# A change to a kernel

A Trainium2 kernel in Tile. Each change is traced through the code before it is run; then its result is given, and at the end why.

## The inputs

From the reference program:

~~~python
D_MODEL = 2048
BATCH = 1
SEQ = 512
DEPTH = 1
CONV_WIDTH = D_MODEL // 2
CONV_K = 3
HEAD_DIM = 128
ATTN_WIDTH = D_MODEL // 2
N_HEADS = ATTN_WIDTH // HEAD_DIM
D_FF = 4 * D_MODEL
BLOCK_Q = 128
EPS = 1e-6
SPLIT_SIZES = (CONV_WIDTH, CONV_WIDTH, CONV_WIDTH,
               ATTN_WIDTH, ATTN_WIDTH, ATTN_WIDTH,
               N_HEADS, D_MODEL, D_MODEL)
IN_COLS = sum(SPLIT_SIZES)
SPLIT_POINTS = tuple(int(v) for v in np.cumsum(SPLIT_SIZES)[:-1])
kernel_name = "hybrid_conv_fox_gated_block"
_drawn_inputs = setup_inputs
def setup_inputs(seed: int = 0) -> dict:
    key = jax.random.key(seed)
    ks = jax.random.split(key, 14)
    nrm = jax.random.normal
    x = nrm(ks[0], (BATCH, SEQ, D_MODEL), jnp.float32)
    g_mix = 1.0 + 0.02 * nrm(ks[1], (DEPTH, D_MODEL), jnp.float32)
    w_in = nrm(ks[2], (DEPTH, D_MODEL, IN_COLS), jnp.float32) * D_MODEL ** -0.5
    b_f = 2.0 + 0.5 * nrm(ks[3], (DEPTH, N_HEADS), jnp.float32)
    b_gate = 0.02 * nrm(ks[4], (DEPTH, 2 * D_MODEL), jnp.float32)
    conv_w = nrm(ks[5], (DEPTH, CONV_K, CONV_WIDTH), jnp.float32) * CONV_K ** -0.5
    w_conv_out = nrm(ks[6], (DEPTH, CONV_WIDTH, D_MODEL), jnp.float32) * CONV_WIDTH ** -0.5
    w_attn_out = nrm(ks[7], (DEPTH, ATTN_WIDTH, D_MODEL), jnp.float32) * ATTN_WIDTH ** -0.5
    w_mix_out = nrm(ks[8], (DEPTH, D_MODEL, D_MODEL), jnp.float32) * D_MODEL ** -0.5
    g_mlp = 1.0 + 0.02 * nrm(ks[9], (DEPTH, D_MODEL), jnp.float32)
    w_ff1 = nrm(ks[10], (DEPTH, D_MODEL, D_FF), jnp.float32) * D_MODEL ** -0.5
    w_ff2 = nrm(ks[11], (DEPTH, D_FF, D_MODEL), jnp.float32) * D_FF ** -0.5
    g_final = 1.0 + 0.02 * nrm(ks[12], (D_MODEL,), jnp.float32)
    return {"x": x, "g_mix": g_mix, "w_in": w_in, "b_f": b_f, "b_gate": b_gate,
            "conv_w": conv_w, "w_conv_out": w_conv_out, "w_attn_out": w_attn_out,
            "w_mix_out": w_mix_out, "g_mlp": g_mlp, "w_ff1": w_ff1, "w_ff2": w_ff2,
            "g_final": g_final}
def setup_inputs(seed=0):
    import zlib
    import numpy as np
    out = dict(_drawn_inputs(seed))
    spreads = {}
    factors = {'g_mix': 2.867, 'b_gate': 8.0, 'g_mlp': 11.716, 'g_final': 8.474}
    for name, (base, spread) in spreads.items():
        noise = np.random.default_rng([zlib.crc32(name.encode()), seed]).standard_normal(out[name].shape)
        drawn = base * np.exp(spread * noise) if base else spread * noise
        out[name] = __import__('jax').numpy.asarray(drawn.astype(out[name].dtype))
    for name, factor in factors.items():
        out[name] = (out[name] * factor).astype(out[name].dtype)
    return out
~~~

## The kernel

This version passes the check below. Parts that the changes do not touch are left out, as marked.

~~~python
from contextlib import ExitStack
import concourse.bass as bass
import concourse.tile as tile
from concourse import mybir
from concourse._compat import with_exitstack
from concourse.masks import make_identity
F32 = mybir.dt.float32
F32R = mybir.dt.float32r
BF16 = mybir.dt.bfloat16
AF = mybir.ActivationFunctionType
ALU = mybir.AluOpType
AX = mybir.AxisListType
P = 128
S = 512
D = 2048
KT = D // P
NT = S // P
HS = S // 2
CW = D // 2
CT = CW // P
AW = D // 2
NH = AW // P
# ... lines 23 to 26 left out
COL_AV = 3 * CW + 2 * AW
COL_F = COL_AV + AW
COL_GC = COL_F + NH
COL_GA = COL_GC + D
VW = AW // 4
V1W = (AW // 2 + NH) // 2
QSCALE = float(P) ** -0.5
WBUF, SHIFT, PAD = 33 * 64, 16, 16
# ... lines 35 to 39 left out
def tile_hybrid_block(ctx: ExitStack, tc, x, g_mix, w_in, b_f, b_gate, conv_w, w_conv_out,
# ... lines 41 to 43 left out
    w_in, w_conv_out, w_attn_out, w_mix_out = w_in[0], w_conv_out[0], w_attn_out[0], w_mix_out[0]
    w_ff1, w_ff2 = w_ff1[0], w_ff2[0]
    const = ctx.enter_context(tc.tile_pool(name="const", bufs=1))
    stat = ctx.enter_context(tc.tile_pool(name="stat", bufs=2))
    main = ctx.enter_context(tc.tile_pool(name="main", bufs=1))
    pp = ExitStack()
    psum = pp.enter_context(tc.tile_pool(name="psum", bufs=1, space=bass.MemoryType.PSUM, reuse_waits="tile"))
    dram = ctx.enter_context(tc.tile_pool(name="dram", bufs=1, space=bass.MemoryType.DRAM))
    def phase(name):
        return tc.tile_pool(name=name, bufs=1, reuse_waits="tile")
    def bank(i, name):
        return psum.tile([P, S], F32, tag=f"p{i}", name=name)
    def pair(i, dt, name):
        return main.tile([P, 2, D], dt, tag=f"t{i}", name=name)
    def otile(shape, name, dt=F32):
        return main.tile(shape, dt, tag="o", name=name, bufs=5)
    v_d = dram.tile([NT, P, AW], F32, name="v_d")
    kq_d = dram.tile([2, NH, P, S], F32, name="kq_d")
    z_d = dram.tile([3, CT, P, S], F32, name="z_d")
    g_d = dram.tile([2, KT, P, S], F32, name="g_d")
    y_d = dram.tile([CT, P, S], F32, name="y_d")
    a_d = dram.tile([CT, P, S], F32, name="a_d")
# ... lines 66 to 70 left out
    ident = const.tile([P, P], F32, name="ident")
# ... lines 72 to 74 left out
    NV = 4 * KT + 3 * CT
    cols = const.tile([P, NV], F32, name="cols")
    bf = const.tile([P, NH], F32, name="bf")
    fl = const.tile([P, NT, NH], F32, name="fl")
    gmixT, gmlpT = cols[:, 0:KT], cols[:, KT:2 * KT]
    bgT = cols[:, 2 * KT:4 * KT]
    cwT = cols[:, 4 * KT:]
    def split(src, hi, lo):
        nc.scalar.activation(out=hi, in_=src, func=AF.Copy)
        nc.vector.tensor_tensor(out=lo, in0=src, in1=hi.bitcast(F32), op=ALU.subtract)
    def sub(out, a, b):
        nc.vector.tensor_tensor(out=out, in0=a, in1=b, op=ALU.subtract)
    def add(out, a, b):
        nc.vector.tensor_tensor(out=out, in0=a, in1=b, op=ALU.add)
    def parts(shape, at=0):
        q, w = shape[1:]
        return tuple(main.tile([P, WBUF], F32R, tag=tag, name=tag, bufs=2)[:, at:at + q * w]
                     .rearrange("p (q c) -> p q c", q=q) for tag in ("th", "tl"))
    otile([P, 2, V1W], "lay")
    for i in range(4):
        main.tile([P, KT // 2, V1W], F32, tag=f"x{i}", name="lay")
# ... lines 96 to 101 left out
    def mm_cols(ps, Sx, hi, lo, first, extra=None, late=0):
        ps = ps[0].rearrange("p (j s) -> p j s", j=2)
        nq = hi.shape[1]
        for qs in (range(nq - late), range(nq - late, nq)):
# ... lines 106 to 120 left out
    def mm_rows(ps, Sx, hi, lo, first):
        nq, w = hi.shape[1], hi.shape[2]
        nb = Sx(0)[0].shape[-1] // P
        outs = [ps[b][:, :w] if len(ps) == nb else ps[0][:, b * w:(b + 1) * w] for b in range(nb)]
        blocks = [slice(b * P, (b + 1) * P) for b in range(nb)]
        for part in range(2):
            for q in range(nq):
                Sh, Sl = Sx(q)
                if part == 0:
                    for b, (o, ts) in enumerate(zip(outs, blocks)):
                        begin = first and q == 0 and (b == 0 or len(ps) == nb)
                        nc.tensor.matmul(o, Sh[:, ts], hi[:, q, :], start=begin, stop=False, skip_group_check=True)
                    for o, ts in zip(outs, blocks):
                        nc.tensor.matmul(o, Sl[:, ts], hi[:, q, :], start=False, stop=False, skip_group_check=True)
                else:
                    for o, ts in zip(outs, blocks):
                        nc.tensor.matmul(o, Sh[:, ts], lo[:, q, :], start=False, stop=q == nq - 1,
                                         skip_group_check=True)
    def mm_blocks(ps, Sx, hi, lo, first):
        for b, o in enumerate(ps):
            ts = slice(b * P, (b + 1) * P)
            mm_rows((o,), lambda q: tuple(e[:, ts] for e in Sx(q)), hi, lo, first)
    def moving(t):
        return lambda q: (t[:, 0, q, :], t[:, 1, q, :])
    free = [0, 1, 2, 3]
# ... lines 146 to 168 stand in the diff
                last.evict()
            if old:
                old.finish()
            for work in self.todo.pop(self.n, ()):
                work()
            if cur:
                cur.go()
            self.cur = p
            self.n += 1
        def end(self):
            while self.cur or self.last or self.old:
                self.step()
    pipe = Pipe()
    class Product:
        def __init__(self, mm, ps, first, move, src, shape, shift, extra=None):
            self.mm, self.ps, self.first, self.move, self.src = mm, ps, first, move, src
            self.shape, self.shift, self.more = shape, shift, extra if isinstance(extra, tuple) else (extra,) if extra else ()
            self.hi, self.evict, self.finish = None, lambda: None, lambda: None
        def high(self):
            self.hi, self.lo = parts(self.shape, self.shift)
            nc.scalar.activation(out=self.hi, in_=self.src, func=AF.Copy)
        def split(self):
            if self.hi is None:
                self.high()
            sub(self.lo, self.src, self.hi.bitcast(F32))
        def go(self):
            self.mm(self.ps(), self.move, self.hi, self.lo, self.first, *self.more)
    class Group:
        order = ((0, 0), (1, 0), (1, 1), (0, 1))
        def __init__(self, view, c1, c2, w, ST, mm, banks, put, scale=1.0, extra={}):
            self.extra = extra
            self.view, self.cs, self.w, self.ST, self.mm, self.banks = view, (c1, c2), w, ST, mm, banks
            self.put, self.scale, self.at, self.X, self.A = put, scale, {}, {}, {}
        def load(self, i, j):
# ... lines 203 to 205 left out
            src = self.view[:, c:c + self.w].rearrange("(q two p) c -> two p q c", two=2, p=P)
# ... lines 207 to 214 left out
        def product(self, n, ij, which, first):
            return Product(self.mm, self.acc(which), first, self.ST(n), self.X[ij], [P, KT // 2, self.w],
                           SHIFT if self.w == HS else 0, self.extra.get(n))
        def snap(self, which, scale=1.0):
            s, ps = otile([P, 2, self.w], "o"), self.A[which]
            if len(ps) == 1:
                nc.scalar.activation(out=s, in_=ps[0][:, :2 * self.w].rearrange("p (b c) -> p b c", b=2), func=AF.Copy,
                                     scale=scale)
            else:
                for b in range(2):
                    nc.scalar.activation(out=s[:, b, :], in_=ps[b][:, :self.w], func=AF.Copy, scale=scale)
            return s
        def plus(self, s, which, scale=1.0):
            ps = self.A[which]
# ... lines 229 to 231 left out
                pairs = [(s[:, b, :], ps[b][:, :self.w]) for b in range(2)]
            for o, p in pairs:
                if scale == 1.0:
                    add(o, p, o)
                else:
                    nc.vector.scalar_tensor_tensor(out=o, in0=p, scalar=scale, in1=o, op0=ALU.mult, op1=ALU.add)
        def done(self, *ij):
            free.append(self.at.pop(ij))
            self.X.pop(ij)
        def begin(self, keep=False, late=False):
            r = self.r = {}
            for ij in ((0, 0), (1, 0)):
                if ij not in self.at:
                    self.load(*ij)
            p = self.product("A11", (0, 0), "a", True)
# ... lines 247 to 253 stand in the diff
            if keep and not late:
                for ij in ((1, 1), (0, 1)):
                    if ij not in self.at:
                        self.load(*ij)
                self.turns = self.turned()
            else:
                self.turns = None
            pipe.step(p, after=next(self.turns) if self.turns else None)
            if not keep:
                self.done(0, 0)
                self.done(1, 0)
        def turned(self, two=False):
            x00, x01, x10, x11 = (self.X[ij] for ij in ((0, 0), (0, 1), (1, 0), (1, 1)))
            def both():
                sub(x01, x11, x01)
                add(x00, x00, x01)
            if two:
                yield both
            else:
                yield lambda: sub(x01, x11, x01)
                yield lambda: add(x00, x00, x01)
            yield lambda: sub(x10, x10, x00)
            yield lambda: sub(x11, x11, x00)
            yield None
            yield None
        def rest(self, ahead=None, hook=lambda n: None):
            r = self.r
            for ij in ((1, 1), (0, 1), (0, 0), (1, 0)):
                if ij not in self.at:
                    self.load(*ij)
            turns = self.turns or self.turned(True)
            def fetch():
                if ahead:
                    ahead.load(*ahead.order[len(ahead.at)])
            def s3():
                r["d1"] = self.snap("d", self.scale)
            def s2():
                r["s2"] = self.snap("a")
            def s1():
                r["s4"] = self.snap("a", self.scale)
                add(r["d1"], r["d1"], r["s4"])
                self.plus(r["s4"], "c", self.scale)
# ... lines 296 to 302 stand in the diff
            pipe.step(p, after=next(turns))
            hook("S3")
            self.done(0, 1)
# ... lines 306 to 316 stand in the diff
            fetch()
# ... lines 318 to 324 stand in the diff
    def chain(groups, ahead=None, hook=lambda n: None):
        for g, after in zip(groups, groups[1:] + [None]):
            if "a" not in g.A:
                g.begin(True)
            g.rest(*((after,) if after else (ahead, hook)))
    def manual():
        E = mybir.EngineType
        return tc.manual_schedule(engines={E.PE, E.DVE, E.Activation, E.Pool, E.SP})
    def eights(t, w=S):
        return tuple(t[:, e].rearrange("p (k s) -> p k s", s=w) for e in range(2))
    def wchunk(view, k0, c0, slot):
        raw = main.tile([P, 4, S], F32, tag=f"x{slot}", name="raw")
        nc.sync.dma_start(out=raw, in_=view[k0 * P:(k0 + 4) * P, c0:c0 + S].rearrange("(q p) c -> p q c", p=P))
        hi, lo = parts([P, 4, S])
        split(raw, hi, lo)
        return hi, lo
    turns = [0]
    def slot(slots):
        turns[0] += 1
        return slots[turns[0] % len(slots)]
    def gemm_t(view, kt, c0, act, banks, consume, slots=(0, 3, 2)):
        ps = [bank(i, "pt") for i in banks]
        for k0 in range(0, kt, 4):
            hi, lo = wchunk(view, k0, c0, slot(slots))
# ... lines 349 to 357 left out
        nc.tensor.matmul(ps, xh, hi, start=first, stop=False)
        nc.tensor.matmul(ps, xh, lo, start=False, stop=False)
        nc.tensor.matmul(ps, xl, hi, start=False, stop=last)
    def gemm_n(view, kt, c0, act, banks, consume, toks=range(NT), slots=(0, 3, 2), between={}):
        ps = {t: bank(i, "pn") for t, i in zip(toks, banks)}
        for k0 in range(0, kt, 4):
            hi, lo = wchunk(view, k0, c0, slot(slots))
            for q in range(4):
                k = k0 + q
                A = {t: act(k, t) for t in toks}
# ... lines 368 to 381 left out
    class Quarters:
        def __init__(self, ph, gT):
            self.gT = gT
            self.ST = {}
            for n in ("A11", "A12"):
                self.tiles(n)
            self.h1 = self.quad(pair(PLACE["S1"], F32, "h1"))
            self.h2 = self.quad(ph.tile([P, 2, D], F32, tag="h", name="h2"))
            self.H = {(0, 0): self.h1[:, 1], (1, 0): self.h1[:, 0], (0, 1): self.h2[:, 1], (1, 1): self.h2[:, 0]}
        def moving(self, n):
# ... lines 392 to 396 left out
        def put(self, n, src, ts=slice(0, HS)):
            split(src[:, :, ts], self.ST[n][:, 0, :, ts], self.ST[n][:, 1, :, ts])
        def block(self, xt, part, t):
# ... lines 400 to 403 left out
            for c in range(4):
                pt = bank(6 + c % 2, "ptr")
# ... lines 406 to 431 left out
    for t in range(NT):
# ... lines 433 to 437 left out
        if t == 0:
            rows = main.tile([NV, P], F32, tag="x3", name="rows")
            r0 = 0
            for src, n in ((g_mix[0], KT), (g_mlp[0], KT), (b_gate[0], 2 * KT)):
                nc.scalar.dma_start(out=rows[r0:r0 + n, :], in_=src.rearrange("(k p) -> k p", p=P))
                r0 += n
            nc.scalar.dma_start(out=rows[r0:r0 + 3 * CT, :], in_=conv_w[0].rearrange("j (k p) -> (j k) p", p=P))
            nc.scalar.dma_start(out=bf, in_=b_f.to_broadcast([P, NH]))
            pv = bank(7, "pv")
            nc.tensor.transpose(pv[:, :NV], rows, ident[:NV, :NV])
            nc.vector.tensor_copy(cols, pv[:, :NV])
    ss1 = const.tile([P, NT, 5], F32, name="ss1")
    nc.vector.memset(ss1[:, :, 4:5], EPS)
    Q1 = Quarters(px, gmixT)
    junk = pair(6, F32, "junk")[:, 1]
    def squares(t):
        for i in range(4):
            square_part(xin[t][:, i * S:(i + 1) * S], ss1[:, t, i:i + 1], junk[:, i * S:(i + 1) * S])
    for t in (0, 1):
        squares(t)
        Q1.block(xin[t], ss1[:, t, :], t)
    for t in (2, 3):
        squares(t)
    Q1.tiles("A22")
    for t in (2, 3):
        Q1.block(xin[t], ss1[:, t, :], t)
    def store_v(c0, w):
# ... lines 465 to 477 stand in the diff
    gV0 = Group(w_in, COL_AV, COL_AV + VW, VW, Q1.moving, mm_rows, ((4,), (3,), (6,), (7,)), store_v(0, VW))
    def kq(hp, banks):
        return Group(w_in, COL_K + hp * HS, COL_Q + hp * HS, HS, Q1.moving, mm_cols, banks, store_kq(hp), QSCALE,
                     extra={"S3": "first"})
    def steady(n):
        return ((2 + n % 2,), (3 - n % 2,), (0,), (1,))
# ... lines 484 to 522 stand in the diff
    nc.gpsimd.memset(maskb, 0.0)
    nc.gpsimd.affine_select(out=maskb, in_=maskb, compare_op=ALU.is_ge, fill=NEG, base=0,
# ... lines 525 to 639 stand in the diff
    M = {}
    M[0, 0], M[0, 1], M[1, 0] = (eights(pair(i, F32R, "m"), HS) for i in (4, 5, 6))
    M[1, 1] = eights(pc_.tile([P, 2, D], F32R, tag="h", name="m"), HS)
    for c in range(4):
        held = main.tile([P, 4, S], F32, tag="x1", name="held")
        def gate(k, j, c=c):
            t = otile([P, S], "gt")
            nc.sync.dma_start(out=t, in_=g_d[k, 4 * c + j])
            return t
        def cons_cv(j, ps, held=held, gate=gate):
            g = gate(0, j)
            nc.vector.tensor_tensor(out=held[:, j, :], in0=ps, in1=g, op=ALU.mult)
        def cons_at(j, ps, held=held, gate=gate, c=c):
            g = gate(1, j)
            nc.vector.tensor_tensor(out=g, in0=ps, in1=g, op=ALU.mult)
            add(g, g, held[:, j, :])
            k = 4 * c + j
            for p in range(2):
                hi, lo = M[p, k // 8]
                split(g[:, p * HS:(p + 1) * HS], hi[:, k % 8, :], lo[:, k % 8, :])
        gemm_t(w_conv_out, CT, c * S, yact, range(4), cons_cv)
        gemm_t(w_attn_out, CT, c * S, aact, range(4, 8), cons_at)
    ss2 = const.tile([P, NT, 5], F32, name="ss2")
# ... lines 663 to 669 left out
    def mact(k, t):
        hi, lo = M[t // 2, k // 8]
# ... lines 672 to 683 left out
    class Blocks:
        def __init__(self):
            self.T, self.at, self.F = {}, {}, {}
            for k, names in enumerate((("A11", "A12"), ("S4", "S3"), ("S2", "A22"))):
                self.piece(k, [(n, c) for n in names for c in (0, 1)])
            self.piece(3, [("S1", 0), ("S1", 1), ("A22", 2), ("A22", 3)])
# ... lines 690 to 694 left out
        def moving(self, n):
# ... lines 696 to 699 left out
        def put(self, name, c, src):
            k, e = self.at[name, c]
            split(src, self.T[k][:, e, 0], self.T[k][:, e, 1])
# ... lines 703 to 716 left out
        def split_banks(self, c):
            for par, name in enumerate(("A11", "A12")):
                k, e = self.at[name, c]
                for q, pt in enumerate(self.F[0, c]):
                    hi, lo = (self.T[k][:, e, h, q, :] for h in range(2))
# ... lines 722 to 728 left out
        def sums(self, c, rest=None):
# ... lines 730 to 754 left out
    def first(c):
        Q2.turn(0, c)
        Q2.gained(0, c)
        Q2.split_first(c)
    def second(c):
        Q2.turn(1, c)
        Q2.gained(1, c)
    gemm_n(w_mix_out, KT, S, mact, (4, 5, 0, 1), add_into(1), between={0: lambda: first(0), 1: lambda: second(0),
                                                                       2: lambda: Q2.sums(0)})
# ... lines 764 to 782 left out
    common, turned = const.tile([P, 1], F32, name="common"), const.tile([P, NT], F32, name="turned")
# ... lines 784 to 789 left out
        pt = bank(5, "mean")
# ... lines 791 to 796 left out
        nc.vector.reciprocal(out=back, in_=common)
# ... lines 798 to 801 left out
        quarters, at = {}, {}
# ... lines 803 to 825 left out
        def put(i, j, v):
            nc.scalar.activation(out=v, in_=v, func=AF.Relu, scale=common)
            quarters[i, j] = v
            if (i, j) == (0, 0):
                c = pf.tile([P, 2, HS], F32, tag="c", name="c")
                square(v, c)
                held.append(c)
            elif j == 0 or ((0, 1) in quarters and (1, 1) in quarters):
                for n, work in zip(SUMS[j], (sums, store)):
                    pipe.fill(n + LATER * (j == 1 and g == DFF // S - 1), lambda work=work: work(j))
# ... lines 836 to 863 left out
    kept, x1, late, begun = {}, {}, {}, set()
# ... lines 865 to 880 left out
    class Unit:
        order = ((0, 0), (1, 0), (0, 1), (1, 1))
        def __init__(self, seg, cg):
            self.seg, self.cg, self.at, self.X, self.A, self.u = seg, cg, {}, {}, {}, None
            self.end = seg == NSEG - 1
            self.final = self.end and cg == 1
        def load(self, i, j):
# ... lines 888 to 890 left out
            src = w_ff2[self.seg * 1024:(self.seg + 1) * 1024, c:c + S].rearrange("(q two p) c -> two p q c", two=2, p=P)
# ... lines 892 to 904 left out
        def product(self, n, src, which, first, *outs):
            p = Product(mm_blocks if self.final and n == "S4" else mm_rows, self.acc(which), first,
                        lambda q: sums_of[self.seg][n](q), src, [P, 4, S], 0)
            def evict():
                for i, j, end in outs:
                    for e in range(2):
                        self.into(i, j, e, which, end and self.end)
            p.evict = evict
            return p
        def into(self, i, j, e, which, end):
# ... lines 915 to 924 left out
            if end and c < 2:
                pipe.fill(8 if which == "b" else 4, lambda: self.gain(t, c))
        def gain(self, t, c):
            xs = x1[t][:, c * S:(c + 1) * S]
            nc.vector.tensor_tensor(out=xs, in0=xs, in1=late["gf"][:, c * S:(c + 1) * S], op=ALU.mult)
        def minus(self, o, a, b):
            return lambda: sub(o, a, b)
        def run(self, ahead, hook):
            X, u, begin = self.X, self.u, self.seg == 0
            last = ahead.final
            order = ((0, 0), (0, 1), (1, 1), (1, 0)) if last else ((0, 0), (0, 1), (1, 0), (1, 1))
            def fetch():
                ahead.load(*order[len(ahead.at)])
            if u is None:
                pipe.step(self.product("A11", X[0, 0], "a", True, (0, 0, False)),
                          after=self.minus(X[0, 0], X[0, 1], X[0, 0]))
                t1 = X[0, 0]
            else:
                pipe.step(self.product("A11", X[0, 0], "a", True, (0, 0, False)))
                t1 = u[:, 1]
                self.done(0, 0)
                fetch()
            hook("A11")
            if u is None:
                u = main.tile([P, 2, 4, S], F32, tag="t5", name="t2")
            pipe.step(self.product("A12", X[1, 0], "b", begin, *(((0, 0, True),) if self.end else ())),
                      after=self.minus(u[:, 0], X[1, 1], t1))
            pipe.step(self.product("S2", u[:, 0], "a", False, (1, 0, False)), self.minus(X[0, 1], X[1, 1], X[0, 1]))
            hook("S2")
            pipe.step(self.product("S3", X[0, 1], "d", True, (1, 1, False)), self.minus(u[:, 0], X[1, 0], u[:, 0]))
            self.done(1, 0)
            fetch()
            self.done(0, 1)
            fetch()
            pipe.step(self.product("S1", t1, "a", False, (1, 1, True)))
            if self.u is None:
                self.done(0, 0)
                fetch()
            hook("S1")
            pipe.step(self.product("A22", u[:, 0], "d", False, (1, 0, True)))
            pipe.step(self.product("S4", X[1, 1], "a", False, (0, 1, True)),
                      self.minus(u[:, 1], ahead.X[0, 1], ahead.X[0, 0]))
            self.done(1, 1)
            fetch()
            hook("S4")
            ahead.u = u
        def close(self):
            X, u = self.X, self.u
            pipe.step(self.product("A11", X[0, 0], "a", True, (0, 0, False)), self.minus(X[0, 1], X[1, 1], X[0, 1]))
            pipe.step(self.product("S3", X[0, 1], "d", True, (1, 1, False)), self.minus(u[:, 0], X[1, 1], u[:, 1]))
            pipe.step(self.product("S2", u[:, 0], "a", False, (1, 0, False)),
                      self.minus(X[0, 1], X[1, 0], u[:, 0]))
            pipe.step(self.product("A22", X[0, 1], "d", False, (1, 0, True)))
            pipe.step(self.product("S1", u[:, 1], "a", False, (1, 1, True)))
            pipe.step(self.product("A12", X[1, 0], "b", False, (0, 0, True)))
            low = []
            def early(p):
# ... lines 982 to 1007 left out
    def during(unit):
        seg, cg = unit.seg, unit.cg
        def hook(n):
            if n == "A11" and (seg, cg) == (0, 0):
                places()
            if cg == 0 and n == ("A11" if seg else "S1"):
                load_sums(seg, 3)
            if n == "S2" and (seg, cg) == (0, 0):
                load_sums(0, 2)
            if n == "S2" and 1 <= seg <= 4:
                work = residual((2 * seg + cg) % 2, (2 * seg + cg - 2) // 2)
                pipe.fill(2, work)
            if n == "S4" and (seg, cg) == (0, 1):
                load_gain()
            if cg == 1 and n != "A11":
                load_sums(seg + 1, ("S2", "S1", "S4").index(n))
        return hook
# ... lines 1025 to 1036 left out
        def at(n):
            if n == "S4":
                mean.append(mean_of_rows())
                for work in behind:
                    work()
            elif n == "S3":
                factors(mean[0])
# ... lines 1044 to 1053 left out
def kernel(**inputs):
# ... lines 1055 to 1061 left out
    for name in _INS:
        a = _np.ascontiguousarray(inputs[name])
        arrays[f"in_{name}_dram"] = a
        args.append(nc.dram_tensor(f"in_{name}_dram", a.shape, _mybir.dt.from_np(a.dtype), kind="ExternalInput").ap())
    for i, (shape, dtype) in enumerate(_OUTS):
        dt = _mybir.dt.from_np(_np.dtype(dtype))
        args.append(nc.dram_tensor(f"out_{i}_dram", shape, dt, kind="ExternalOutput").ap())
# ... lines 1069 to 1073 left out
~~~

## The check

Each version is built for the chip and then run in the instruction-level simulator with its race detector on. The run must end, and the outputs must be finite and agree with the reference within bounds. A version can fail by a data race, a semaphore race, a deadlock, NaN or inf, wrong values, a read of memory that it has not written, or a refusal by the build. The simulator fills memory that was never written with NaN and refuses most reads of bytes that still belong to an earlier tile. Tile gives a tile its slot at its first write; tiles of one tag take their slots in the order in which the code first writes them, while other ready work may be reordered; a deadlock over slots is found when the kernel is built.

## Change 1, to the kernel above

~~~diff
--- before.py
+++ after.py
@@ -146,23 +146,29 @@
     class Pipe:
         def __init__(self):
             self.cur = self.last = self.old = None
-            self.todo, self.n = {}, 0
+            self.todo, self.n, self.visits = {}, 0, []
         def fill(self, wait, work):
             self.todo.setdefault(self.n + wait, []).append(work)
         def drain(self):
             for n in sorted(self.todo):
                 for work in self.todo.pop(n):
                     work()
-        def step(self, p=None, sub=None, after=None, early=None):
+        def step(self, p=None, sub=None, after=None, early=None, guest=False):
             last, cur, old = self.last, self.cur, self.old
             self.last, self.old = cur, last
             if early:
                 last.evict()
                 early(p)
+            visit = self.visits.pop(0) if guest and self.visits else None
+            if visit:
+                p.high()
+                visit.first()
             if sub:
                 sub()
             if p:
                 p.split()
+            if visit:
+                visit.second()
             if after:
                 after()
             if last and not early:
@@ -247,7 +253,7 @@
             def evict():
                 r["s1"] = self.snap("a")
             p.evict = evict
-            pipe.step(p)
+            pipe.step(p, guest=True)
             p = self.product("A12", (1, 0), "b", True)
             p.evict = lambda: self.plus(r["s1"], "b")
             p.finish = lambda: self.put(0, 0, r["s1"])
@@ -296,7 +302,7 @@
             def put1():
                 self.put(1, 1, r["d1"])
                 self.put(0, 1, r["s4"])
-            pipe.step(self.product("S4", (1, 1), "c", True), after=next(turns))
+            pipe.step(self.product("S4", (1, 1), "c", True), after=next(turns), guest=True)
             hook("S4")
             p = self.product("S3", (0, 1), "d", True)
             p.evict = s3
@@ -306,11 +312,11 @@
             fetch()
             p = self.product("S2", (0, 0), "a", False)
             p.evict = s2
-            pipe.step(p, after=next(turns))
+            pipe.step(p, after=next(turns), guest=True)
             hook("S2")
             p = self.product("A22", (1, 0), "d", False)
             p.evict, p.finish = lambda: self.plus(r["s2"], "d"), lambda: self.put(1, 0, r["s2"])
-            pipe.step(p, after=next(turns))
+            pipe.step(p, after=next(turns), guest=True)
             self.done(0, 0)
             fetch()
             self.done(1, 0)
@@ -318,7 +324,7 @@
             hook("A22")
             p = self.product("S1", (1, 1), "a", False)
             p.evict, p.finish = s1, put1
-            pipe.step(p)
+            pipe.step(p, guest=True)
             self.done(1, 1)
             fetch()
             hook("S1")
@@ -465,13 +471,13 @@
         def put(i, j, v):
             c = c0 + j * w
             n = min(w, AW - c)
-            nc.sync.dma_start(out=v_d[2 * i:2 * i + 2, :, c:c + n].rearrange("t p c -> p t c"), in_=v[:, :, :n])
+            nc.gpsimd.dma_start(out=v_d[2 * i:2 * i + 2, :, c:c + n].rearrange("t p c -> p t c"), in_=v[:, :, :n])
             if n < w:
                 add(fl[:, 2 * i:2 * i + 2, :], v[:, :, n:], bf.unsqueeze(1).to_broadcast([P, 2, NH]))
         return put
     def store_kq(hp):
         def put(i, j, v):
-            nc.sync.dma_start(out=kq_d[j, 2 * hp:2 * hp + 2, :, i * HS:(i + 1) * HS].rearrange("b p c -> p b c"), in_=v)
+            nc.gpsimd.dma_start(out=kq_d[j, 2 * hp:2 * hp + 2, :, i * HS:(i + 1) * HS].rearrange("b p c -> p b c"), in_=v)
         return put
     cV = COL_AV + AW // 2
     gV1 = Group(w_in, cV, cV + V1W, V1W, Q1.moving, mm_rows, ((0, 1), (2, 3), (6, 7), (4, 5)), store_v(AW // 2, V1W))
@@ -484,39 +490,21 @@
     heads = [gV0] + [kq(hp, ((a,), (3,), (6,), (7,))) for hp, a in enumerate((0, 1, 2, 5))]
     for g in heads:
         g.begin()
+        g.order = ((1, 1), (0, 1), (0, 0), (1, 0))
     pipe.end()
     Q1.sums()
     ph.close()
-    for g in heads:
-        g.rest()
-    chain([gV1])
-    pipe.end()
     ph = ExitStack()
     pb = ph.enter_context(phase("pb"))
-    def at(name, shape=None, dt=F32):
-        return pb.tile(shape or [P, S], dt, tag="at", name=name, bufs=6)
-    fa = const.tile([P, NT, NH], F32, name="fa")
-    nc.scalar.activation(out=fa, in_=fl, func=AF.Abs)
-    nc.scalar.activation(out=fa, in_=fa, func=AF.Exp, scale=-1.0)
-    nc.scalar.activation(out=fa, in_=fa, func=AF.Ln, bias=1.0)
-    lf = const.tile([P, NT, NH], F32, name="lf")
-    nc.vector.tensor_scalar(out=lf, in0=fl, scalar1=0.0, scalar2=None, op0=ALU.min)
-    nc.vector.tensor_tensor(out=lf, in0=lf, in1=fa, op=ALU.subtract)
-    ut = at("ut")
+    def at(name, tag, shape=None, dt=F32):
+        return pb.tile(shape or [P, S], dt, tag=tag, name=name)
+    TAGS = ("kT", "qT", "vv", "p", "pt", "ov")
+    for tag in TAGS:
+        at("lay", tag, [P, S + 2])
+    ut = at("ut", "p")
     nc.gpsimd.memset(ut, 1.0)
     nc.gpsimd.affine_select(out=ut[:, :P], in_=ut[:, :P], compare_op=ALU.is_ge, fill=0.0, base=0,
                             pattern=[[1, P]], channel_multiplier=-1)
-    pc = bank(4, "pc")
-    for t in range(NT):
-        nc.tensor.matmul(pc[:NH, t * P:], lf[:, t, :], ut[:, :S - t * P], start=(t == 0), stop=(t == NT - 1))
-    ncT = at("ncT", [NH, S])
-    nc.vector.tensor_scalar(out=ncT, in0=pc[:NH, :], scalar1=-1.0, scalar2=None, op0=ALU.mult)
-    pcn = bank(5, "pcn")
-    for t in range(NT):
-        nc.tensor.transpose(pcn[:, t * NH:(t + 1) * NH], ncT[:, t * P:(t + 1) * P], ident[:NH, :NH])
-    cn = const.tile([P, NT, NH], F32, name="cn")
-    nc.vector.tensor_scalar(out=cn.rearrange("p t h -> p (t h)"), in0=pcn[:, :NT * NH], scalar1=-1.0, scalar2=None,
-                            op0=ALU.mult)
     identb = const.tile([P, P], BF16, name="identb")
     nc.vector.tensor_copy(identb, ident)
     maskb = const.tile([P, P], BF16, name="maskb")
@@ -525,115 +513,212 @@
                             pattern=[[-1, P]], channel_multiplier=1)
     cparts = pb.tile([96, S], BF16, name="cparts")
     nc.gpsimd.memset(cparts, 0.0)
-    c1 = at("c1", [NH, S])
-    nc.vector.tensor_copy(cparts[0:NH, :], ncT)
-    nc.vector.tensor_tensor(out=c1, in0=ncT, in1=cparts[0:NH, :], op=ALU.subtract)
-    nc.vector.tensor_copy(cparts[32:32 + NH, :], c1)
-    c1b = at("c1b", [NH, S], BF16)
-    nc.vector.tensor_copy(c1b, c1)
-    c2 = at("c2", [NH, S])
-    nc.vector.tensor_tensor(out=c2, in0=c1, in1=c1b, op=ALU.subtract)
-    nc.vector.tensor_copy(cparts[64:64 + NH, :], c2)
     sel = pb.tile([96, NH, P], BF16, name="sel")
     nc.gpsimd.memset(sel, 0.0)
     for b in range(3):
         nc.vector.tensor_copy(sel[32 * b:32 * b + NH, :, :],
                               identb[0:NH, 0:NH].unsqueeze(2).to_broadcast([NH, NH, P]))
-    mt = [0]
-    def m1(name):
-        mt[0] += 1
-        return bank(4 + mt[0] % 4, name)
-    def attend(h):
-        kT, qT = at("kT"), at("qT")
-        nc.sync.dma_start(out=kT, in_=kq_d[0, h])
-        nc.sync.dma_start(out=qT, in_=kq_d[1, h])
-        vv = at("vv", [P, NT, P])
-        nc.sync.dma_start(out=vv, in_=v_d[:, :, h * P:(h + 1) * P].rearrange("t p c -> p t c"))
-        o = bank(4, "o")
-        for qi in range(NT):
-            n = (qi + 1) * P
-            qs = slice(qi * P, n)
-            sc = bank(5 + 2 * (qi % 2), "sc")
-            nc.tensor.matmul(sc[:, :n], qT[:, qs], kT[:, :n], start=True, stop=False)
-            nc.tensor.matmul(sc[:, :n], sel[:, h, :], cparts[:, :n], start=False, stop=False)
-            nc.tensor.matmul(sc[:, qs], identb, maskb, start=False, stop=True)
-            nm = stat.tile([P, 1], F32, tag="nm", name="nm")
-            nc.vector.tensor_reduce(out=nm, in_=sc[:, :n], axis=AX.X, op=ALU.max, negate=True)
-            bias = stat.tile([P, 1], F32, tag="bias", name="bias")
-            nc.vector.scalar_tensor_tensor(out=bias, in0=nm, scalar=cn[:, qi, h:h + 1], in1=cn[:, qi, h:h + 1],
-                                           op0=ALU.subtract, op1=ALU.add)
-            p = at("p")
-            sm = stat.tile([P, 1], F32, tag="sm", name="sm")
-            nc.scalar.activation(out=p[:, :n], in_=sc[:, :n], func=AF.Exp, bias=bias, accum_out=sm)
-            rs = stat.tile([P, 1], F32, tag="rs", name="rs")
-            nc.vector.reciprocal(out=rs, in_=sm)
-            nc.vector.tensor_scalar(out=p[:, :n], in0=p[:, :n], scalar1=rs, scalar2=None, op0=ALU.mult)
-            tp = bank(6, "tp")
-            for ki in range(qi + 1):
-                nc.tensor.transpose(tp[:, ki * P:(ki + 1) * P], p[:, ki * P:(ki + 1) * P], ident)
-            pt = at("pt")
-            nc.vector.tensor_copy(pt[:, :n], tp[:, :n])
-            for ki in range(qi + 1):
-                nc.tensor.matmul(o[:, qs], vv[:, ki, :], pt[:, ki * P:(ki + 1) * P], start=(ki == 0), stop=(ki == qi))
-        ov = at("ov")
-        nc.scalar.activation(out=ov, in_=o, func=AF.Copy)
-        nc.sync.dma_start(out=a_d[h], in_=ov)
-    def conv_job(f):
-        cv, cc, cb = at("cv"), at("cc"), at("cb")
-        for k, t in enumerate((cb, cc, cv)):
-            nc.sync.dma_start(out=t, in_=z_d[k, f])
-        u = at("u", [P, S + 2])
-        nc.gpsimd.memset(u[:, 0:2], 0.0)
-        nc.vector.tensor_tensor(out=u[:, 2:], in0=cv, in1=cc, op=ALU.mult)
-        w = [cwT[:, i * CT + f:i * CT + f + 1] for i in range(3)]
-        y = at("y")
-        nc.vector.tensor_scalar(out=y, in0=u[:, 0:S], scalar1=w[0], scalar2=None, op0=ALU.mult)
-        for i in (1, 2):
-            nc.vector.scalar_tensor_tensor(out=y, in0=u[:, i:S + i], scalar=w[i], in1=y, op0=ALU.mult, op1=ALU.add)
-        nc.vector.tensor_tensor(out=y, in0=cb, in1=y, op=ALU.mult)
-        nc.sync.dma_start(out=y_d[f], in_=y)
+    fa, lf = const.tile([P, NT, NH], F32, name="fa"), const.tile([P, NT, NH], F32, name="lf")
+    cn = const.tile([P, NT, NH], F32, name="cn")
+    def log_forget():
+        nc.scalar.activation(out=fa, in_=fl, func=AF.Abs)
+        nc.scalar.activation(out=fa, in_=fa, func=AF.Exp, scale=-1.0)
+        nc.scalar.activation(out=fa, in_=fa, func=AF.Ln, bias=1.0)
+        nc.vector.tensor_scalar(out=lf, in0=fl, scalar1=0.0, scalar2=None, op0=ALU.min)
+        nc.vector.tensor_tensor(out=lf, in0=lf, in1=fa, op=ALU.subtract)
+    class Visit:
+        def __init__(self, first, second=lambda: None):
+            self.first, self.second = first, second
+    made = {}
+    def summed():
+        pc = bank(4, "pc")
+        for t in range(NT):
+            nc.tensor.matmul(pc[:NH, t * P:], lf[:, t, :], ut[:, :S - t * P], start=(t == 0), stop=(t == NT - 1))
+        ncT = made["ncT"] = at("ncT", "pt", [NH, S])
+        nc.vector.tensor_scalar(out=ncT, in0=pc[:NH, :], scalar1=-1.0, scalar2=None, op0=ALU.mult)
+    def parted():
+        ncT, pcn = made["ncT"], bank(5, "pcn")
+        for t in range(NT):
+            nc.tensor.transpose(pcn[:, t * NH:(t + 1) * NH], ncT[:, t * P:(t + 1) * P], ident[:NH, :NH])
+        c1, c1b, c2 = at("c1", "p", [NH, S]), at("c1b", "ov", [NH, S], BF16), at("c2", "vv", [NH, S])
+        nc.vector.tensor_copy(cparts[0:NH, :], ncT)
+        nc.vector.tensor_tensor(out=c1, in0=ncT, in1=cparts[0:NH, :], op=ALU.subtract)
+        nc.vector.tensor_copy(cparts[32:32 + NH, :], c1)
+        nc.vector.tensor_copy(c1b, c1)
+        nc.vector.tensor_tensor(out=c2, in0=c1, in1=c1b, op=ALU.subtract)
+        nc.vector.tensor_copy(cparts[64:64 + NH, :], c2)
+        nc.vector.tensor_scalar(out=cn.rearrange("p t h -> p (t h)"), in0=pcn[:, :NT * NH], scalar1=-1.0,
+                                scalar2=None, op0=ALU.mult)
+    ROWS = ((0, 1), (2,), (3,))
+    class Rows:
+        def __init__(self, h, rows):
+            self.h, self.at, self.n = h, [], 0
+            for qi in rows:
+                self.at.append((qi, self.n))
+                self.n += (qi + 1) * P
+        def fetch(self):
+            for name, k in (("kT", 0), ("qT", 1)):
+                made[name] = at(name, name)
+                nc.gpsimd.dma_start(out=made[name], in_=kq_d[k, self.h])
+        def values(self):
+            made["vv"] = at("vv", "vv").rearrange("p (t c) -> p t c", t=NT)
+            nc.gpsimd.dma_start(out=made["vv"], in_=v_d[:, :, self.h * P:(self.h + 1) * P].rearrange("t p c -> p t c"))
+        def scores(self, i):
+            self.sc = bank((5, 7)[i % 2], "sc")
+            for qi, c in self.at:
+                n, qs = (qi + 1) * P, slice(qi * P, (qi + 1) * P)
+                o = self.sc[:, c:c + n]
+                nc.tensor.matmul(o, made["qT"][:, qs], made["kT"][:, :n], start=True, stop=False)
+                nc.tensor.matmul(o, sel[:, self.h, :], cparts[:, :n], start=False, stop=False)
+                nc.tensor.matmul(o[:, qs], identb, maskb, start=False, stop=True)
+        def weigh(self):
+            self.p, self.sm, bias = at("p", "p"), [], []
+            for qi, c in self.at:
+                nm = stat.tile([P, 1], F32, tag="nm", name="nm")
+                nc.vector.tensor_reduce(out=nm, in_=self.sc[:, c:c + (qi + 1) * P], axis=AX.X, op=ALU.max, negate=True)
+                bias.append(stat.tile([P, 1], F32, tag="bias", name="bias"))
+                c_q = cn[:, qi, self.h:self.h + 1]
+                nc.vector.scalar_tensor_tensor(out=bias[-1], in0=nm, scalar=c_q, in1=c_q, op0=ALU.subtract, op1=ALU.add)
+            for (qi, c), b in zip(self.at, bias):
+                self.sm.append(stat.tile([P, 1], F32, tag="sm", name="sm"))
+                cs = slice(c, c + (qi + 1) * P)
+                nc.scalar.activation(out=self.p[:, cs], in_=self.sc[:, cs], func=AF.Exp, bias=b, accum_out=self.sm[-1])
+        def normed(self):
+            for (qi, c), sm in zip(self.at, self.sm):
+                rs = stat.tile([P, 1], F32, tag="rs", name="rs")
+                nc.vector.reciprocal(out=rs, in_=sm)
+                cs = slice(c, c + (qi + 1) * P)
+                nc.vector.tensor_scalar(out=self.p[:, cs], in0=self.p[:, cs], scalar1=rs, scalar2=None, op0=ALU.mult)
+        def turned(self):
+            self.tp = bank(6, "tp")
+            for c in range(0, self.n, P):
+                nc.tensor.transpose(self.tp[:, c:c + P], self.p[:, c:c + P], ident)
+        def kept(self):
+            self.pt = at("pt", "pt")
+            nc.vector.tensor_copy(self.pt[:, :self.n], self.tp[:, :self.n])
+        def out(self):
+            if self.at[0][0] == 0:
+                made["o"] = bank(4, "o")
+            for qi, c in self.at:
+                for ki in range(qi + 1):
+                    nc.tensor.matmul(made["o"][:, qi * P:(qi + 1) * P], made["vv"][:, ki, :],
+                                     self.pt[:, c + ki * P:c + (ki + 1) * P], start=(ki == 0), stop=(ki == qi))
+        def stored(self):
+            ov = at("ov", "ov")
+            nc.scalar.activation(out=ov, in_=made["o"], func=AF.Copy)
+            nc.gpsimd.dma_start(out=a_d[self.h], in_=ov)
+    rows = [Rows(h, r) for h in range(NH) for r in ROWS]
+    def visit(i):
+        def of(k):
+            return rows[k] if 0 <= k < len(rows) else None
+        a, b, c = of(i - 2), of(i - 1), of(i)
+        def first():
+            if a:
+                a.out()
+            if b:
+                b.turned()
+            if c:
+                c.scores(i)
+            if b:
+                b.kept()
+            if c:
+                c.weigh()
+            if a and a.at[-1][0] == NT - 1:
+                a.stored()
+            if c and c.at[-1][0] == NT - 1 and i + 1 < len(rows):
+                rows[i + 1].fetch()
+            if a and a.at[-1][0] == NT - 1 and b:
+                b.values()
+        return Visit(first, c.normed if c else lambda: None)
+    def put_z(g):
+        def put(i, j, v):
+            f = 4 * (g % 2) + 2 * j
+            nc.gpsimd.dma_start(out=z_d[g // 2, f:f + 2, :, i * HS:(i + 1) * HS].rearrange("b p c -> p b c"), in_=v)
+        return put
+    def put_g(f):
+        def put(i, j, v):
+            for b in range(2):
+                k = j * KT + f + b
+                nc.scalar.activation(out=v[:, b, :], in_=v[:, b, :], func=AF.Sigmoid, bias=bgT[:, k:k + 1])
+            nc.gpsimd.dma_start(out=g_d[j, f:f + 2, :, i * HS:(i + 1) * HS].rearrange("b p c -> p b c"), in_=v)
+        return put
+    class Conv:
+        def __init__(self, f):
+            self.f = f
+        def fetch(self):
+            self.cv, self.cc, self.cb = (at(n, n) for n in ("kT", "qT", "vv"))
+            for k, t in enumerate((self.cb, self.cc, self.cv)):
+                nc.gpsimd.dma_start(out=t, in_=z_d[k, self.f])
+        def first(self):
+            u, y = self.u, self.y = at("u", "p", [P, S + 2]), at("y", "pt")
+            nc.gpsimd.memset(u[:, 0:2], 0.0)
+            nc.vector.tensor_tensor(out=u[:, 2:], in0=self.cv, in1=self.cc, op=ALU.mult)
+            nc.vector.tensor_scalar(out=y, in0=u[:, 0:S], scalar1=self.tap(0), scalar2=None, op0=ALU.mult)
+        def tap(self, i):
+            return cwT[:, i * CT + self.f:i * CT + self.f + 1]
+        def second(self):
+            for i in (1, 2):
+                nc.vector.scalar_tensor_tensor(out=self.y, in0=self.u[:, i:S + i], scalar=self.tap(i), in1=self.y,
+                                               op0=ALU.mult, op1=ALU.add)
+            nc.vector.tensor_tensor(out=self.y, in0=self.cb, in1=self.y, op=ALU.mult)
+            nc.gpsimd.dma_start(out=y_d[self.f], in_=self.y)
     def apart(i):
         spare = bank(i, "spare")
         def extra(q, Sh, h):
             if q == 4:
                 nc.tensor.matmul(spare[:, :192], h[:, :P], Sh[:, :192], start=True, stop=True)
         return {"S4": extra}
-    n = 0
-    for g in (4, 2, 0, 5, 3, 1):
-        def put_z(i, j, v, g=g):
-            f = 4 * (g % 2) + 2 * j
-            nc.sync.dma_start(out=z_d[g // 2, f:f + 2, :, i * HS:(i + 1) * HS].rearrange("b p c -> p b c"), in_=v)
-        if n < NH // 2:
-            for h in (2 * n, 2 * n + 1):
-                attend(h)
-        chain([Group(w_in, g * S, g * S + HS, HS, Q1.moving, mm_cols, steady(n), put_z,
-                     extra=apart(4) if n == NH // 2 else {})])
+    def projected(n, c1, c2, put):
+        return Group(w_in, c1, c2, HS, Q1.moving, mm_cols, steady(n), put)
+    zs = [projected(n, g * S, g * S + HS, put_z(g)) for n, g in enumerate((4, 2, 0, 5, 3, 1))]
+    gates = [projected(len(zs) + n, COL_GC + f * P, COL_GA + f * P, put_g(f)) for n, f in enumerate(range(0, KT, 2))]
+    convs = [Conv(f) for f in range(CT)]
+    acts = {}
+    def raws():
+        for src, tags in ((y_d, (0, 1)), (a_d, (2, 3))):
+            for i in range(2):
+                for k in range(4):
+                    yield src, tags[i], 4 * i + k
+    todo = list(enumerate(raws()))
+    def take(n):
+        for e, (src, tag, k) in [todo.pop(0) for _ in range(min(n, len(todo)))]:
+            if tag not in acts:
+                acts[tag] = eights(pair(tag, F32R, "act"))
+            raw = at("raw", TAGS[e % len(TAGS)])
+            nc.gpsimd.dma_start(out=raw, in_=src[k])
+            hi, lo = acts[tag]
+            pipe.fill(1, lambda raw=raw, hi=hi, lo=lo, k=k: split(raw, hi[:, k % 4, :], lo[:, k % 4, :]))
+    def during(g):
+        def first_z(n):
+            if n == "S4":
+                pipe.fill(1, log_forget)
+                rows[0].fetch()
+            elif n == "S3":
+                pipe.visits += [Visit(summed), Visit(parted)] + [visit(i) for i in range(len(rows) + 2)]
+            elif n == "S2":
+                pipe.fill(2, rows[0].values)
+        def gate(n):
+            i = gates.index(g)
+            if i < CT // 2 and n in ("S4", "S1"):
+                job = convs[2 * i + (n == "S1")]
+                job.fetch()
+                pipe.fill(2, job.first)
+                pipe.fill(3, job.second)
+            if g is gates[-1] and n != "S4":
+                take({"S3": 3, "S2": 3, "A22": 4, "S1": 4}[n])
+        return first_z if g is zs[0] else gate if g in gates else lambda n: None
+    seq = heads + [gV1] + zs + gates
+    with manual():
+        for g, after in zip(seq, seq[1:] + [None]):
+            if "a" not in g.A:
+                g.begin(True)
+            g.rest(after, during(g))
+        take(2)
         pipe.end()
-        n += 1
-    for f in range(CT):
-        conv_job(f)
-    for f in range(0, KT, 2):
-        def put_g(i, j, v, f=f):
-            for b in range(2):
-                k = j * KT + f + b
-                nc.scalar.activation(out=v[:, b, :], in_=v[:, b, :], func=AF.Sigmoid, bias=bgT[:, k:k + 1])
-            nc.sync.dma_start(out=g_d[j, f:f + 2, :, i * HS:(i + 1) * HS].rearrange("b p c -> p b c"), in_=v)
-        chain([Group(w_in, COL_GC + f * P, COL_GA + f * P, HS, Q1.moving, mm_cols, steady(n), put_g,
-                     extra=apart(4) if f % 6 == 2 else {})])
-        pipe.end()
-        n += 1
-    def split_from(src, tags):
-        r = []
-        for i in range(2):
-            hi, lo = eights(pair(tags[i], F32R, "act"))
-            for k in range(4):
-                raw = at("raw")
-                nc.sync.dma_start(out=raw, in_=src[4 * i + k])
-                split(raw, hi[:, k, :], lo[:, k, :])
-            r.append((hi, lo))
-        return lambda k: tuple(e[:, k % 4, :] for e in r[k // 4])
-    yact = split_from(y_d, (0, 1))
-    aact = split_from(a_d, (2, 3))
+        pipe.drain()
+    def acted(*tags):
+        return lambda k: tuple(e[:, k % 4, :] for e in acts[tags[k // 4]])
+    yact, aact = acted(0, 1), acted(2, 3)
     ph.close()
     ph = ExitStack()
     pc_ = ph.enter_context(phase("pc"))
~~~

### Trace

1. Hunks in order.
   - `Pipe`: adds `visits` and `guest`. A guest step pops one visit, calls `p.high()` and `visit.first()` before `sub` and `p.split()`, then `visit.second()` before `after`.
   - `Group.begin`: A11 becomes a guest step.
   - `Group.rest`: S4, S2, A22 and S1 become guest steps. S3 does not.
   - `store_v`, `store_kq`: the DMA queue moves from `nc.sync` to `nc.gpsimd`.
   - `heads`: their `order` is set. The separate `g.rest()` loop and `chain([gV1])` go.
   - Pool `pb`: tag `at` with 6 slots becomes six tags (kT, qT, vv, p, pt, ov) of one slot each.
   - The forget-gate arithmetic moves into `log_forget`, `summed` and `parted`. It uses const tiles `fa`, `lf`, `cn`, banks 4 and 5, and `cparts`.
   - `attend` becomes `Rows` with visits, on banks 4, 5, 6 and 7. `conv_job` becomes `Conv`. `split_from` becomes `take`.
   - One loop over `seq` under `manual()` replaces the chains.

2. Does the number of visits fit the guest steps? `ROWS` has 3 entries and `NH` is 8, so there are 24 rows. The list is 2 + 26 = 28 visits. They are appended in the hook at "S3" of `zs[0]`. After that `zs[0]` has three guest steps (S2, A22, S1), and `zs[1]` to `zs[5]` have five each, which makes 25. The total is 28, so the last visit falls on S1 of `zs[5]`, before any gate group's convolution takes the kT, qT and vv tags.

3. Do the group banks collide as groups flow together? A product split at step n runs `go` at n+1, since `cur.go()` acts on the previous step's product. It is evicted at n+2 and finished at n+3. `steady(n)` alternates banks 2 and 3 for a and b, with 0 for c and 1 for d. S1 of group n, on bank 2, is evicted at n+2. The next A11 goes at n+2 on bank 3, and its A12 goes on bank 2 at n+3. The next S4, on bank 0, goes at n+4, after `s1` read c at n+2. These banks are ordered. For `gV1` the banks are (0,1), (2,3), (6,7), (4,5), and `zs[0]` starts on 2, whose b reads ended in `begin`.

4. Do the row tags wait on later code? In visit i, `b.turned()` reads the p tile before `c.weigh()` first writes the next one. `a.out()` reads pt before `b.kept()` writes the next. The kT and qT fetch for row i+1 comes after `scores` of the last row of a head. `values` comes after `a.out()` of the old head's last row. Each new first write follows the old tile's last read in code order, so no slot cycle shows here.

5. When are the forget-gate values ready? `fl` is completed by `gV1`'s `put`, through the finish of S1. With `gV1` S1 at step n, `zs[0]` takes A11 at n+1, A12 at n+2 and S4 at n+3. The finish runs at n+3. So `fl` is complete within the S4 step, and `log_forget` may be emitted in any later step.

6. In which step does `log_forget` run? Call the S4 step of `zs[0]` number s, meaning `self.n == s` inside it. The step ends with `self.n += 1`, and only then does `hook("S4")` run, so `self.n` is s+1. `pipe.fill(1, log_forget)` uses `self.todo.setdefault(self.n + wait, [])`, which is key s+2. The next step, S3, has `self.n == s+1` and pops key s+1, which does not hold it. The step after that, S2, pops s+2 and emits `log_forget`. The printed `rest` and the hunk line numbers leave no other `pipe.step` between S4, S3 and S2: lines 296 to 302 are in one hunk, 303 is the S3 step, and the S2 step stands at 309.

7. In which step does `summed` run, and where within it? `hook("S3")` runs after step s+1 and does `pipe.visits += [Visit(summed), Visit(parted)] + ...`. The S2 step, s+2, is called with `guest=True`, so `self.visits.pop(0)` yields `Visit(summed)`. Within `step`, `visit.first()` precedes `p.split()`, `after()`, `last.evict()` and `old.finish()`. The loop `for work in self.todo.pop(self.n, ())` follows all of those. So in step s+2 the code emits `summed` first and `log_forget` afterwards.

8. Does anything else write `lf` before then? `summed` issues `nc.tensor.matmul(pc[:NH, t * P:], lf[:, t, :], ut[:, :S - t * P], ...)` for t = 0 to 3. `lf` comes from `const.tile([P, NT, NH], F32, name="lf")`, a fresh tile. Its only writers are the `tensor_scalar` and `tensor_tensor` lines inside `log_forget`. The earlier version wrote `lf` in line before its matmul, and that block was removed. No other printed line names it, and a tile gets its slot only at its first write. So the four matmuls read `lf` before any write to it.

9. Could scheduling repair the order? Dependencies follow the order in which the code makes the accesses. The later write of `lf` becomes a write after a read, so it waits for the matmul and does not feed it. Under `manual()` each engine's written order is kept as well. A reader placed before its only writer sees unwritten bytes on every schedule.

10. What would follow from the read? Unwritten SBUF holds NaN, so `pc`, `ncT`, `cparts` and `cn` would take it, and then every score. That is later than the read itself, which is met first, whether the builder notices a tile with no slot or the simulator notices unwritten memory.

11. The remaining places, briefly. `rows[0].values` is filled at hook "S2" with wait 2, key s+5. `parted` runs at s+3 and uses the vv tag for `c2`; the first `out` is in visit 2, at S4 of `zs[1]`. That order holds. `Conv` fills `first` before `second` by one step, after its fetch. GpSimd gains DMAs, memsets and `affine_select`, all on SBUF or DRAM; no PSUM operand reaches it. Both matmul operands `lf` and `ut` are F32 in SBUF, which is legal.

12. Weighing. The visit count, banks and tags fit together. The one certain fault is `lf`: read by `summed` at the start of the S2 step, written by `log_forget` at the end of that same step. The forecast is a failure by a read of memory that was never written. NaN is the second possibility, should the read be let through.

Verdict before the run: it reads memory that it has not written, or goes out of bounds (chance of passing: 4 in 100).

### Result

The version read memory that it had not written, or went out of bounds.

~~~text
RuntimeError: Attempt to read data for sbuf tensor lf_930 (id: 79) accessed memory that's uninitialized
~~~

## Trying a fix

Steps 6 to 8 of the trace found this: `lf_930` in the message is the const tile `lf`, read by `summed` in step s+2 before `log_forget` writes it there. A wait of 0 selects key s+1, the S3 step, after `fl` is complete and before `summed`.

~~~diff
--- before.py
+++ after.py
@@ -692,5 +692,5 @@
         def first_z(n):
             if n == "S4":
-                pipe.fill(1, log_forget)
+                pipe.fill(0, log_forget)
                 rows[0].fetch()
             elif n == "S3":
~~~

The S3 step now emits `log_forget` from key s+1; `gV1` finished `fl` in step s and `summed` follows in step s+2, so the read finds written bytes. No tile or bank is added. The remaining risk is hidden: the next `Conv.fetch` and some `take` loads reuse a one-slot tag before the old tile's last reader is emitted. Those look like waits without a cycle, but left-out lines may decide, so a pass is likely but not certain. Chance of passing: 72 in 100.

The patched version passed the check.

The pass confirms that `log_forget` in the S3 step gives `summed` written bytes, and that the one-slot reuse in `Conv.fetch` and `take` closes no cycle; the patched version was not run on a chip. The patch cures the fault and gives up nothing of the change: the work is only emitted one step earlier. Calling `log_forget()` straight from the "S4" hook would also precede `summed`.

## Why change 1 failed

The deciding rule is in the code of `step`: visits run near the top, and the work due at `self.n` runs after the eviction and the finish. Work filed for the step in which its reader is a visit therefore comes too late. Before the change the forget-gate lines stood in line, ahead of the matmuls that use them.

A chip would be harmed: the matmuls would take whatever bytes the slot held, and `cn` and `cparts` would be wrong (not run).

The trace in hindsight. Steps 6 to 8 decided it, and their recount holds, as do the 28 visits and 28 guest steps.

Step 3 is false in "whose b reads ended in `begin`": A12 is evicted two steps after its own, in the S3 step of `rest`. Step 11 is false in "GpSimd gains DMAs, memsets and `affine_select`": the memsets and the `affine_select` were already on GpSimd; the DMAs are new.

Step 3 rests on left-out lines for which bank each product takes. Step 10's spread of NaN was not run.

Step 11 did not look at the next fetch: a `Conv` job fetched at "S1" runs `second` one step after the following gate's S4, whose hook has by then fetched into the same tags. The pass of the patched version shows that this ends in a wait, and shows the remaining visits, tags and DMA moves clean in the simulator.

To carry over. When in-line work is moved into deferred callbacks, compute the step at which each producer and consumer runs, counting whether the hook fires before or after the counter advances. If both land in one step, check which list that step serves first.
